# A change to a kernel

A Trainium2 kernel in raw Bass. Each change is traced through the code before it is run; then its result is given, and at the end why.

## The inputs

From the reference program:

~~~python
D_MODEL = 1024
BATCH = 1
SEQ = 128
DEPTH = 2
DEC_BATCH = 1
DEC_SEQ = 256
PAST_LEN = 128
GRID_W = 64
ROPE_BASE = 10000.0
DIFF_HEADS = 4
DIFF_DH = 64
DIFF_WIDTH = DIFF_HEADS * 2 * DIFF_DH
POOL_GROUPS = 4
POOL_WIDTH = D_MODEL - DIFF_WIDTH
POOL_GC = POOL_WIDTH // POOL_GROUPS
POOL_WINDOWS = (2, 4, 8, 16)
Q_BLOCK = 128
W_IN_A = 3 * DIFF_WIDTH + POOL_WIDTH
MLSTM_HEADS = 8
MLSTM_DH = D_MODEL // MLSTM_HEADS
MLSTM_CHUNK = 64
N_GATES = 4
W_IN_C = 4 * D_MODEL + N_GATES * MLSTM_HEADS
D_FF = 2816
N_EXPERTS = 8
TOP_K = 2
D_FF_EXPERT = 1792
LN_EPS = 1e-5
kernel_name = "diffattn_pool_mlstm_moe_prefix_dit_step"
~~~

The reference program's inputs, by name, type and shape:

~~~text
x_prompt: float32 [1, 128, 1024]
x_sample: float32 [1, 256, 1024]
c: float32 [1, 1024]
cache_k: float32 [1, 1, 4, 128, 128]
cache_v: float32 [1, 1, 4, 128, 128]
state_C: float32 [1, 1, 2, 8, 128, 128]
state_n: float32 [1, 1, 2, 8, 128]
state_m: float32 [1, 1, 2, 8]
c_ctx: float32 [1024]
ada_w: float32 [2, 1024, 6144]
ada_b: float32 [2, 6144]
ln_g: float32 [2, 2, 1024]
ln_b: float32 [2, 2, 1024]
w_in_a: float32 [1, 1024, 2048]
diff_lambda: float32 [1, 4, 64]
diff_norm_g: float32 [1, 128]
pool_w: float32 [1, 4, 128, 128]
pool_scale: float32 [1, 512]
w_out_a: float32 [1, 1024, 1024]
ffn_w_gu: float32 [1, 1024, 5632]
ffn_w_down: float32 [1, 2816, 1024]
w_in_c: float32 [1, 1024, 4128]
b_gates_c: float32 [1, 32]
mlstm_norm_g: float32 [1, 1024]
w_out_c: float32 [1, 1024, 1024]
router_w: float32 [1, 1024, 8]
router_b: float32 [1, 8]
moe_w_gu: float32 [1, 8, 1024, 3584]
moe_w_down: float32 [1, 8, 1792, 1024]
~~~

## The kernel

This version passes the check below. Parts that the changes do not touch are left out, as marked.

~~~python
import math
from contextlib import ExitStack
import numpy as np
import concourse.bass as bass
from concourse import mybir
D = 1024
KT = D // 128
T = 384
TT = T // 128
HA = 4
HM = 8
FF = 2816
FC = FF // 128
NE = 8
FE = 1792
MC = FE // 256
NBMAX = (2 * T + NE * 127) // 128
ALPHA = 4.0 ** 0.25
EPS = 1e-5
# ... lines 20 to 24 left out
RING = 6
# ... lines 26 to 36 left out
assert sum(1 for x in INC_ORDER if x[0] == "a") == KT * (LATE[1] - LATE[0])
U_INC_N = U_INC_T + len(INC_ORDER)
U_OUTC = U_INC_N + KT
U_MOE = U_OUTC + KT
ADA_UNITS = {FIRST: [U_ADA_FIRST + i for i in range(KT * (FIRST[1] - FIRST[0]))],
             EARLY: [U_ADA_EARLY + i for i in range(KT * (EARLY[1] - EARLY[0]))],
# ... lines 43 to 48 stand in the diff
def constants():
    p = np.arange(128)
    cols = {}
    cols["ident"] = np.eye(128)
# ... lines 53 to 75 left out
    cols["small"] = np.tile(np.array([EPS, 1.0, 0.0]), (128, 1))
# ... lines 77 to 81 left out
    def pool(n_tokens):
        m = np.zeros((4, n_tokens, n_tokens), np.float32)
        for g, w in enumerate(WINDOWS):
            for to in range(n_tokens):
                lo, hi = max(to - w // 2, 0), min(to + w // 2 - 1, n_tokens - 1)
# ... lines 87 to 99 left out
        self.eng, self.sem, self.base, self.n = eng, sem, 0, 0
    def step(self, ins):
        ins.then_inc(self.sem, 1)
        self.n += 1
        self.eng.wait_ge(self.sem, self.base + self.n)
def backbone_step(nc, a, out, scr):
# ... lines 106 to 108 left out
    with ctx:
        def sb(name, shape, dt=f32):
            return ctx.enter_context(nc.sbuf_tensor(name, shape, dt))
        def sem(name):
            return ctx.enter_context(nc.semaphore(name))
        raw = sb("raw", [128, RING, 1024])
        whi = sb("whi", [128, RING, 1024], f32r)
        wlo = sb("wlo", [128, RING, 1024], f32r)
        X = sb("X", [128, TT, D])
# ... lines 118 to 123 left out
        cr = sb("cr", [128, 3, 128], f32r)
# ... lines 125 to 142 left out
        ctl = sb("ctl", [1, 17], i32)
        slot_u = sb("slot_u", [128, TT, 2], u32)
        wts = sb("wts", [128, TT, 2])
# ... lines 146 to 148 left out
        def C(name, parts=128, lo=0, n=None):
            o, w = CAT[name]
            n = w - lo if n is None else n
            return cst[0:parts, o + lo:o + lo + n]
# ... lines 153 to 165 left out
        lng = area([128, D], 9216)
        lnb = area([128, D])
# ... lines 168 to 200 left out
        E = area([128, 2, 512])
# ... lines 202 to 226 left out
        bb = area([128, 4, NE])
# ... lines 228 to 235 left out
        Yg = area([128, TT, 2, D], 3072)
        PS = ctx.enter_context(nc.psum_tensor("PS", [128, 8, 512], f32))
        raw_full = [sem(f"raw_full{r}") for r in range(RING)]
        hi_made = sem("hi_made")
        lo_made = sem("lo_made")
        unit_used = sem("unit_used")
# ... lines 242 to 301 left out
        normed = sem("normed")
        x_done = sem("x_done")
        ln_in = sem("ln_in")
# ... lines 305 to 342 left out
        def stream(sp, first, last):
            for n in range(first, last):
                if n >= RING:
                    sp.wait_ge(lo_made, n - RING + 1)
                src = source(n)
# ... lines 348 to 350 left out
                sp.dma_start(dst, src).then_inc(raw_full[n % RING], 16)
        class Splits:
            def __init__(self, eng, upper):
                self.eng, self.upper, self.n = eng, upper, 0
            def upto(self, last):
                while self.n <= min(last, U_MOE - 1):
                    n, s = self.n, self.n % RING
                    if self.upper:
                        if n >= RING:
                            self.eng.wait_ge(unit_used, n - RING + 1)
                        self.eng.wait_ge(raw_full[s], 16 * (n // RING + 1))
                        self.eng.activation(whi[:, s, :], raw[:, s, :], ACT.Copy).then_inc(hi_made, 1)
                    else:
                        self.eng.wait_ge(hi_made, n + 1)
                        self.eng.tensor_tensor(wlo[:, s, :], raw[:, s, :], whi[:, s, :].bitcast(f32),
                                               ALU.subtract).then_inc(lo_made, 1)
                    self.n += 1
        def t_product(pe, n, w):
# ... lines 369 to 372 left out
            pe.wait_ge(lo_made, n + 1)
# ... lines 374 to 378 left out
            last.then_inc(unit_used, 1)
        def n_product(pe, n, sh, sl, first, final):
            s = n % RING
            pe.wait_ge(lo_made, n + 1)
# ... lines 383 to 388 left out
            last.then_inc(unit_used, 1)
        def pe_ada_vectors(pe):
# ... lines 391 to 393 left out
            pe.transpose(PS[:, 4, 64:128], lnrow, C("ident", 64, 0, 64)).then_inc(crow_t, 1)
# ... lines 395 to 417 left out
        def pe_ada_unit(s, q, k, n):
# ... lines 419 to 421 left out
            pe.wait_ge(lo_made, n + 1)
# ... lines 423 to 426 left out
            last.then_inc(unit_used, 1)
# ... lines 428 to 448 left out
        def act_ada_unit(s, q, k, n):
            act = s.eng
            act.wait_ge(unit_used, n + 1)
            if k == KT - 1:
# ... lines 453 to 457 left out
                act.activation(arow[0:4, :].rearrange("p (a n) -> p a n", a=2), PS[0:4, s.acc:s.acc + 2, :],
                               ACT.Copy).then_inc(arow_made, 1)
            s.sp_.upto(n + RING)
        def act_ada_after(s, q, k):
            if q % 3 == 2 and 2 <= k <= 5:
                grp, half = (k - 2) // 2, (k - 2) % 2
                s.eng.wait_ge(gate_spread, 4 * sum(1 for x in GATES if x < q) + k - 1)
                s.eng.activation(gate_bc[:, (q % 6) // 3, grp, 512 * half:512 * half + 512], PS[:, s.spr, :],
                                 ACT.Copy).then_inc(gate_made, 1)
# ... lines 467 to 500 left out
        def pe_turn(pe, st):
            for t in range(TT):
# ... lines 503 to 506 left out
                else:
                    pe.wait_ge(normed, TT * (st - 1) + t + 1)
# ... lines 509 to 512 left out
        def act_turn_tile(act, st, t, parts=True):
# ... lines 514 to 518 left out
            for i in range(KT):
                last = act.activation(H32[:, i, 128 * t:128 * t + 128],
                                      PS[:, 2 * t + i // 4, 128 * (i % 4):128 * (i % 4) + 128], ACT.Identity,
                                      bias=modc[:, 2 * sub, i, grp:grp + 1], scale=modc[:, 2 * sub + 1, i, grp:grp + 1])
# ... lines 523 to 527 left out
        def dve_turn_tile(dve, st, t):
            dve.wait_ge(hh_made, TT * st + t + 1)
            dve.tensor_tensor(Hl[:, :, 128 * t:128 * t + 128], H32[:, :, 128 * t:128 * t + 128],
                              Hh[:, :, 128 * t:128 * t + 128].bitcast(f32), ALU.subtract).then_inc(hl_made, 1)
        def dve_norm_sum(dve, ch, st, t, src):
# ... lines 533 to 536 left out
            if st:
                dve.wait_ge(x_done, TT * (st - 1) + t + 1)
# ... lines 539 to 544 left out
        def dve_norm_scale(dve, st, t):
            dve.wait_ge(rstd_made, TT * st + t + 1)
            dve.tensor_scalar(X[:, t, :], X[:, t, :], mv[:, t, 0:1], rstd[:, t:t + 1],
                              ALU.subtract, ALU.mult).then_inc(normed, 1)
        def dve_norm(dve, ch, st, ready, turn=True, from_=None):
            src = from_ or (lambda t: PS[:, 2 * t:2 * t + 2, :])
# ... lines 551 to 560 left out
        def act_rstd(act, ch, st, t):
            act.wait_ge(var_made, TT * st + t + 1)
            ch.step(act.activation(rstd[:, t:t + 1], mv[:, t, 1:2], ACT.Ln, bias=C("small", 128, 0, 1)))
            act.activation(rstd[:, t:t + 1], rstd[:, t:t + 1], ACT.Exp, scale=-0.5).then_inc(rstd_made, 1)
        def act_norm(act, ch, st, turn=True, parts=True):
# ... lines 566 to 576 left out
        def pool_norm_load(pool, st):
            if st:
                pool.wait_ge(x_done, TT * st)
            for i, (dst, name) in enumerate(((lng, "ln_g"), (lnb, "ln_b"))):
                pool.dma_start(dst, a[name][st // 2, st % 2:st % 2 + 1, :].to_broadcast([128, D])
# ... lines 582 to 588 stand in the diff
                    pool.wait_ge(normed, TT * st + t + 1)
                ch.step(pool.tensor_tensor(X[:, t, :], X[:, t, :], lng, ALU.mult))
                pool.tensor_tensor(X[:, t, :], X[:, t, :], lnb, ALU.add).then_inc(x_done, 1)
        def pe_mixer0(pe):
# ... lines 593 to 602 left out
            for h in range(HA):
                pe.matmul(PS[:, h, 0:256], C("rot"), qT[:, h, 128:T], start=True, stop=True)
                pe.matmul(PS[:, h, 256:512], C("rot"), kT[:, h, 128:T], start=True, stop=True).then_inc(rot_made, 1)
            pe.wait_ge(att_loaded, 64)
            for h in range(HA):
                last = pe.transpose(PS[:, 4, 128 * h:128 * h + 128], ck[:, h, :], C("ident"))
            last.then_inc(ck_turned, 1)
            for h in range(HA):
                last = pe.transpose(PS[:, 5, 128 * h:128 * h + 128], kT[:, h, 0:128], C("ident"))
# ... lines 612 to 685 left out
        def act_mixer0(act, ch, sp_):
            for m in range(8):
                act.wait_ge(unit_used, U_INA_T + m + 1)
                b, freed, _ = b67(W_INA + m)
                act.activation((qT if m < 4 else kT)[:, m % 4, :], PS[:, b, 0:T], ACT.Copy).then_inc(freed, 1)
                sp_.upto(U_INA_T + m + RING)
            sp_.upto(U_ADA_EARLY - 1)
            act.wait_ge(unit_used, U_ADA_EARLY)
            for t in range(TT):
                act.activation(Vn[:, t, :], PS[:, 2 * t, :], ACT.Copy).then_inc(v_made, 1)
            sp_.upto(U_ADA_EARLY + RING - 1)
            act.wait_ge(ck_turned, 1)
            act.activation(ckT.rearrange("p h n -> p (h n)"), PS[:, 4, :], ACT.Copy).then_inc(ck_copied, 1)
            act.wait_ge(ck_turned, 2)
            act.activation(kn.rearrange("p h n -> p (h n)"), PS[:, 5, :], ACT.Copy).then_inc(ck_copied, 1)
            for g_ in range(5):
                if g_ < 4:
# ... lines 703 to 705 left out
                    act.activation(pT, PS[:, 6 + g_ % 2, 0:T], ACT.Copy).then_inc(pool_c, 1)
                if g_:
                    act.wait_ge(pool_s, g_)
                    act.activation(Hh[:, 3 + g_, :], o32[:, (g_ - 1) % 2, :], ACT.Copy).then_inc(pool_hi, 1)
            log_exp(act)
            ada = Ada(act, "act", sp_, EARLY)
            for i in range(NU + 3):
                if i < NU:
# ... lines 714 to 717 left out
                    for j in range(2):
                        act.activation(pr[:, r, j, 0:nk], PS[:, j, 0:nk], ACT.Exp, scale=0.125,
                                       bias=att[:, r, 2 + j:3 + j], accum_out=att[:, r, 4 + j:5 + j]).then_inc(ex_made, 1)
                if 0 <= i - 1 < NU:
# ... lines 722 to 726 left out
                    act.activation(aT[:, u % 2, 0:nk], PS[:, 2, 0:nk], ACT.Copy).then_inc(at_made, 1)
                if 0 <= i - 2 < NU:
# ... lines 729 to 735 left out
                    ch.step(act.activation(att[:, r, 9:10], att[:, r, 8:9], ACT.Ln, scale=1.0 / 128,
                                           bias=C("small", 128, 0, 1)))
                    act.activation(att[:, r, 10:11], att[:, r, 9:10], ACT.Exp, scale=-0.5).then_inc(o_sq, 1)
                if 0 <= i - 3 < NU:
# ... lines 740 to 746 left out
                    ch.step(act.activation(o32[:, r, 0:128], PS[:, 4, 0:128], ACT.Identity,
                                           scale=ngc[:, 0:1], bias=C("small", 128, 2, 1)))
                    act.activation(Hh[:, h, 128 * qt:128 * qt + 128], o32[:, r, 0:128], ACT.Copy).then_inc(o_hi, 1)
                ada.units(ADA_EARLY_AT[i])
            ada.finish()
        def dve_mixer0(dve, ch, sp_):
# ... lines 753 to 755 left out
            dve.wait_ge(unit_used, U_ADA_EARLY)
# ... lines 757 to 761 left out
            for h in range(HA):
# ... lines 763 to 767 left out
                dve.tensor_tensor(x, x, tmp, ALU.add).then_inc(roped, 1)
                dve.wait_ge(roped, h + 1)
            for g_ in range(4):
# ... lines 771 to 774 left out
                dve.tensor_tensor(Hl[:, 4 + g_, :], o32[:, g_ % 2, :], Hh[:, 4 + g_, :].bitcast(f32),
                                  ALU.subtract).then_inc(pool_lo, 1)
            ada = Ada(dve, "dve", sp_, EARLY, ch)
            for i in range(NU + 3):
                if i < NU:
# ... lines 780 to 787 left out
                    dve.scalar_tensor_tensor(pr[:, r, 0, 0:nk], pr[:, r, 1, 0:nk], att[:, r, 7:8],
                                             pr[:, r, 0, 0:nk], ALU.mult, ALU.add).then_inc(mix_made, 1)
# ... lines 790 to 795 left out
                if 0 <= i - 3 < NU:
# ... lines 797 to 799 left out
                    dve.tensor_tensor(Hl[:, h, 128 * qt:128 * qt + 128], o32[:, r, 0:128],
                                      Hh[:, h, 128 * qt:128 * qt + 128].bitcast(f32), ALU.subtract).then_inc(o_lo, 1)
# ... lines 802 to 818 left out
        def act_ffn(act, ch, sp_):
            for c in range(FC):
                act.wait_ge(unit_used, FFN_AT["g", c] + 1)
# ... lines 822 to 828 left out
                act.activation(gu_h[:, c % 2, :], ftmp[:, c % 2, :], ACT.Copy).then_inc(guh_made, 1)
                sp_.upto(FFN_AT["u", c] + RING)
            sp_.upto(FFN_AT["d", FC - 1] + RING)
        def dve_ffn(dve, ch, sp_):
            for c in range(FC):
                sp_.upto(FFN_AT["g", c] + RING)
                dve.wait_ge(unit_used, FFN_AT["u", c] + 1)
# ... lines 836 to 840 left out
                dve.tensor_tensor(gu_l[:, c % 2, :], ftmp[:, c % 2, :], gu_h[:, c % 2, :].bitcast(f32),
                                  ALU.subtract).then_inc(gul_made, 1)
# ... lines 843 to 862 left out
        e_made = sem("e_made")
# ... lines 864 to 870 left out
        rd_done = sem("rd_done")
# ... lines 872 to 892 left out
        def pe_mixer1(pe):
# ... lines 894 to 911 left out
            for i, (x, t) in enumerate(rows):
                last = pe.transpose(PS[:, 3, 16 * i:16 * i + 16], x[:, 128 * t:128 * t + 128], C("ident", 16, 0, 16))
# ... lines 914 to 919 left out
            for i in range(NM + 3):
                if i < NM:
                    h, d, r = unit(i)
                    if d == 0:
# ... lines 924 to 929 left out
                        else:
                            pe.wait_ge(p_done, i)
                        pe.matmul(PS[:, 0, 0:128], kM[:, h, 0:128], qM[:, h, 0:128], start=True, stop=True)
                        pe.matmul(PS[:, 0, 128:T], kM[:, h, 128:256], qM[:, h, 128:T], start=True, stop=True)
                        pe.matmul(PS[:, 1, 0:256], kM[:, h, 256:T], qM[:, h, 128:T], start=True, stop=True
                                  ).then_inc(st_made, 1)
                    if i >= 1:
                        pe.wait_ge(e_made, i)
                    row = cr[0:16, 0, r:r + 1].to_broadcast([16, 128])
                    spans = ((0, 384, 0), (384, 512, 256)) if d == 0 else ((0, 256, 0), (256, 512, 128))
                    for lo, hi, tok in spans:
                        for part in (nmh, nml):
                            pe.matmul(PS[:, 2, lo:hi], row, part[:, tok:tok + hi - lo],
                                      start=(lo == 0 and part is nmh), stop=False, skip_group_check=True)
                    for lo in (0, 128, 384):
                        last = pe.matmul(PS[:, 2, lo:lo + 128], cr[:, 0, :], cr[:, 1 + d, :],
                                         start=False, stop=(lo == 384), skip_group_check=True)
                    last.then_inc(d_made, 1)
                    if i >= 1:
                        pe.wait_ge(qw_made, i)
                    pe.matmul(PS[:, 4, 0:256], row, wih, start=True, stop=False)
                    pe.matmul(PS[:, 4, 0:256], row, wil, start=False, stop=True).then_inc(wb_made, 1)
                if 0 <= i - 1 < NM:
                    u = i - 1
                    h, d, r = unit(u)
                    pe.wait_ge(p_done, u + 1)
                    pe.wait_ge(cn_in[d], 16 * (h + 1))
                    pe.wait_ge(cn_col, u + 1)
                    if u >= 1:
                        pe.wait_ge(rd_done, u)
                    P_ = E[:, u % 2, :]
                    b = 3
                    spans = (((0, 0, 0),), ((128, 1, 0),), ((256, 1, 1), (384, 2, 1))) if d == 0 else \
                        (((0, 0, 0),), ((128, 1, 0), (256, 2, 0)), ((384, 2, 1),))
                    for t in range(TT):
                        dst = PS[:, b, 129 * t:129 * t + 129]
                        for j, (col, key, _) in enumerate(spans[t]):
                            last = pe.matmul(dst, P_[:, col:col + 128], V1[:, key, h, :], start=(j == 0),
# ... lines 968 to 977 left out
                if i < NM and i % 2 == 0:
# ... lines 979 to 981 left out
                    pe.transpose(PS[:, 7, 0:128], kM[:, h, 0:128], C("ident")).then_inc(km_turned, 1)
                if i >= 3 and i % 2 == 1:
# ... lines 984 to 986 left out
                    for t in range(TT):
                        last = pe.transpose(PS[:, 7, 128 * t:128 * t + 128], hn[:, t, :], C("ident"))
                    last.then_inc(ht_turned, 1)
            pe.wait_ge(ht_made, HM)
            pe.transpose(PS[0:16, 7, 0:128], nfin, C("ident")).then_inc(nf_turned, 1)
        def act_rows_a(act, ch):
            act.wait_ge(gates_mm, 1)
            act.activation(g[0], PS[0:16, 4, 0:T], ACT.Identity, bias=bgi[:, 0:1]).then_inc(gi_made, 1)
        def act_rows_b(act, ch):
            act.wait_ge(nab_made, 1)
            ch.step(act.activation(g[2], g[2], ACT.Exp))
            act.activation(g[2], g[2], ACT.Ln, bias=C("small", 16, 1, 1)).then_inc(soft_made, 1)
        def act_rows_c(act, ch):
            act.wait_ge(rows_made, 1)
            act.activation(g[4], g[3], ACT.Exp, scale=-1.0).then_inc(rows_exp, 1)
            act.activation(wint, g[2][:, 128:T], ACT.Exp, scale=-1.0, bias=m0c[:, 0:1]).then_inc(rows_exp, 1)
            act.activation(g[5][:, 0:128], g[0][:, 0:128], ACT.Exp, bias=gm[:, 1:2]).then_inc(rows_exp, 1)
            act.activation(nmh, negM, ACT.Copy).then_inc(minus_hi, 1)
            act.wait_ge(rows_exp, 2)
            act.activation(wih, wint, ACT.Copy).then_inc(minus_hi, 1)
# ... lines 1007 to 1040 left out
        def act_mixer1(act, ch, sp_):
            act_rows_a(act, ch)
            ada = Ada(act, "act", sp_, LATE)
            for i, (kind, m) in enumerate(INC_ORDER):
# ... lines 1045 to 1047 left out
                act.wait_ge(unit_used, U_INC_T + i + 1)
# ... lines 1049 to 1052 left out
                else:
                    act.activation(dst, PS[:, b, 0:T], ACT.Copy, scale=(1.0, SCL)[m // 8]).then_inc(freed, 1)
# ... lines 1055 to 1062 left out
            act.wait_ge(unit_used, U_OUTC)
            act.wait_ge(x_done, 2 * TT)
            for t in range(TT):
                act.activation(V1[:, t, 0:4, 0:128], PS[:, 2 * t, :].rearrange("p (h n) -> p h n", h=4),
                               ACT.Copy).then_inc(v1_act, 1)
# ... lines 1068 to 1070 left out
            for i in range(NM + 3):
                if i < NM:
                    h, d, r = unit(i)
                    act.wait_ge(d_made, i + 1)
                    if i >= 2:
                        act.wait_ge(num_made, i - 1)
                    for t, lo, hi in KEYS[d]:
                        last = act.activation(E[:, i % 2, lo:hi], PS[:, 2, lo:hi], ACT.Exp,
                                              bias=nat[:, t, r:r + 1])
                    last.then_inc(e_made, 1)
                if 0 <= i - 1 < NM:
                    u = i - 1
                    h, d, r = unit(u)
                    act.wait_ge(c_made, u + 1)
                    if u >= 2:
                        act.wait_ge(c_out[d], 16 * h)
                    act.activation(Co[:, d, 0:128], PS[:, 7, 0:128], ACT.Copy)
                    act.activation(nfin[:, r:r + 1], PS[:, 7, 128:129], ACT.Copy).then_inc(co_made, 1)
                if i >= 2 and i % 2 == 0 and i // 2 <= HM:
                    h = i // 2 - 1
                    act.wait_ge(hvar, h + 1)
                    ch.step(act.activation(hrs, hmv[:, :, 1], ACT.Ln, bias=C("small", 128, 0, 1)))
                    act.activation(hrs, hrs, ACT.Exp, scale=-0.5).then_inc(hrstd, 1)
                if i >= 3 and i % 2 == 1:
                    h = (i - 3) // 2
                    act.wait_ge(ht_made, h + 1)
                    act.activation(Hh[:, h, :], ht, ACT.Copy).then_inc(mh_hi, 1)
            act.wait_ge(nf_turned, 1)
            act.activation(nfT, PS[0:16, 7, 0:128], ACT.Copy).then_inc(nf_made, 1)
        def dve_mixer1(dve, ch, sp_):
# ... lines 1101 to 1106 left out
            for src, hi, lo in ((negM, nmh, nml), (wint, wih, wil)):
                dve.wait_ge(minus_hi, 2)
                dve.tensor_tensor(lo, src, hi.bitcast(f32), ALU.subtract).then_inc(minus_lo, 1)
# ... lines 1110 to 1112 left out
            dve.wait_ge(unit_used, U_OUTC)
            dve.wait_ge(x_done, 2 * TT)
# ... lines 1115 to 1119 left out
            for i in range(NM + 3):
                if i < NM:
# ... lines 1122 to 1127 left out
                    dve.wait_ge(e_made, i + 1)
                    e = E[:, i % 2, :]
# ... lines 1130 to 1138 left out
                        dve.tensor_scalar(kw[:, 0, :], PS[:, 7, 0:128], nat[:, 6, h:h + 1], None, ALU.mult)
                        dve.tensor_scalar(kw[:, 1, :], PS[:, 7, 0:128], nat[:, 6, 8 + h:9 + h], None,
                                          ALU.mult).then_inc(kw_made, 1)
                if 0 <= i - 1 < NM:
                    u = i - 1
                    h, d, r = unit(u)
                    dve.wait_ge(num_made, u + 1)
                    num = PS[:, 3, 0:387].rearrange("p (t n) -> p t n", t=TT)
                    den = rd[:, d, :].unsqueeze(2)
                    ch.step(dve.tensor_scalar(den, num[:, :, 128:129], -1.0, None, ALU.mult))
                    ch.step(dve.tensor_tensor(den, den, num[:, :, 128:129], ALU.max))
                    ch.step(dve.tensor_tensor(den, den, nat[:, 3:6, r:r + 1], ALU.max))
                    ch.step(dve.reciprocal(den, den))
                    rb = den.to_broadcast([128, TT, 128])
                    if d == 0:
                        dve.tensor_tensor(hs, num[:, :, 0:128], rb, ALU.mult).then_inc(rd_done, 1)
                    else:
# ... lines 1156 to 1158 left out
                        dve.tensor_tensor(ht3, num[:, :, 0:128], rb, ALU.mult).then_inc(rd_done, 1)
                        dve.wait_ge(rd_done, u + 1)
                        ch.step(dve.tensor_tensor(hs, hs, ht3, ALU.add))
# ... lines 1162 to 1170 left out
                        for t in range(TT):
                            last = dve.tensor_scalar(hn[:, t, :], hs[:, t, :], hmv[:, t, 0:1], hrs[:, t:t + 1],
                                                     ALU.subtract, ALU.mult)
                        last.then_inc(hn_made, 1)
                if i >= 3 and i % 2 == 1:
# ... lines 1176 to 1180 left out
                    dve.tensor_tensor(Hl[:, h, :], ht, Hh[:, h, :].bitcast(f32), ALU.subtract).then_inc(mh_lo, 1)
# ... lines 1182 to 1189 left out
        def pool_mixer1(pool, ch):
            pool.wait_ge(gates_mm, 1)
            pool.wait_ge(x_done, 2 * TT)
# ... lines 1193 to 1205 left out
            for u in range(NM):
                h, d, r = unit(u)
                pool.wait_ge(co_made, u + 1)
                pool.dma_start(out["C"][0, 0, d, h], Co[:, d, 0:128]).then_inc(c_out[d], 16)
# ... lines 1210 to 1229 left out
        eguh_made = sem("eguh_made")
        egul_made = sem("egul_made")
        y_made = sem("y_made")
        yb_free = sem("yb_free")
# ... lines 1234 to 1239 stand in the diff
            E_ORDER += [("gu", c, q) for q in range(4)]
            if c < MC - 1:
                E_ORDER += [("dn", c - 1, q) for q in range(2)]
        E_ORDER += [("dn", c, q) for c in (MC - 2, MC - 1) for q in range(2)]
        assert len(E_ORDER) == UB
        FILLS = [sum(1 for n in range(U_MOE) if n % RING == s) for s in range(RING)]
        def pe_route(pe):
            for t in range(TT):
                pe.wait_ge(h32_made, 3 * TT + t + 1)
                for k in range(KT):
                    last = pe.matmul(PS[:, 0, NE * t:NE * t + NE], H32[:, k, 128 * t:128 * t + 128], rwt[:, k, :],
                                     start=(k == 0), stop=(k == KT - 1))
            last.then_inc(logit_made, 1)
            for i in range(6):
                t, half = i // 2, i % 2
                for k in range(4):
                    last = pe.transpose(PS[:, 2 + i, 128 * k:128 * k + 128],
                                        H32[:, 4 * half + k, 128 * t:128 * t + 128], C("ident"))
                last.then_inc(hn_turned, 1)
            pe.wait_ge(chosen, 1)
            for t in range(TT):
                for j in range(t + 1):
                    pe.matmul(PS[:, 1, NE * t:NE * t + NE], C("strict" if j == t else "ones"), asum[:, j, :],
                              start=(j == 0), stop=(j == t))
            for j in range(TT):
                last = pe.matmul(PS[:, 1, 3 * NE:4 * NE], C("ones"), asum[:, j, :], start=(j == 0), stop=(j == TT - 1))
            last.then_inc(rank_made, 1)
        def act_route(act, ch):
            for i in range(6):
                t, half = i // 2, i % 2
                act.wait_ge(hn_turned, i + 1)
                act.activation(Hn[:, t, 512 * half:512 * half + 512], PS[:, 2 + i, :], ACT.Copy).then_inc(hn_copied, 1)
            act.wait_ge(gap_made, 1)
            act.activation(e2[:, :, 1:2], e2[:, :, 0:1], ACT.Exp).then_inc(gap_exp, 1)
        def dve_route(dve, ch):
            bc3 = lambda x: x.unsqueeze(1).to_broadcast([128, TT, NE])
            dve.wait_ge(logit_made, 1)
            ch.step(dve.tensor_tensor(lg, PS[:, 0, 0:3 * NE].rearrange("p (t e) -> p t e", t=TT), bc3(rbb[:, :]),
                                      ALU.add))
# ... lines 1279 to 1281 left out
            dve.tensor_tensor(e2[:, :, 0:1], top8[:, :, 1:2], top8[:, :, 0:1], ALU.subtract).then_inc(gap_made, 1)
# ... lines 1283 to 1286 left out
            for kk in range(2):
                for t in range(TT):
                    last = dve.tensor_scalar(oh[:, kk, t, :], C("iota8"), idxf[:, t, kk:kk + 1], None, ALU.is_equal)
            ch.step(last)
            dve.tensor_tensor(asum, oh[:, 0], oh[:, 1], ALU.add).then_inc(chosen, 1)
            dve.wait_ge(gap_exp, 1)
            ch.step(dve.tensor_scalar(wts[:, :, 1:2], e2[:, :, 1:2], 1.0, None, ALU.add))
            ch.step(dve.reciprocal(wts[:, :, 0:1], wts[:, :, 1:2]))
            ch.step(dve.tensor_tensor(wts[:, :, 1:2], wts[:, :, 0:1], e2[:, :, 1:2], ALU.mult))
            dve.wait_ge(rank_made, 1)
            ch.step(dve.tensor_copy(bb[:, 0, :], PS[:, 1, 3 * NE:4 * NE]))
# ... lines 1298 to 1303 stand in the diff
            ch.step(dve.scalar_tensor_tensor(rk, bc3(bb[:, 3, :]), 128.0,
                                             PS[:, 1, 0:3 * NE].rearrange("p (t e) -> p t e", t=TT), ALU.mult, ALU.add))
            for kk in range(2):
                last = dve.tensor_tensor(wk[:, kk], oh[:, kk], rk, ALU.mult)
            ch.step(last)
            for kk in range(2):
                last = dve.tensor_reduce(slf[:, :, kk:kk + 1], wk[:, kk], AX.X, ALU.add)
            ch.step(last)
            dve.tensor_copy(slot_u[:, :, :], slf)
            ch.step(dve.tensor_tensor(eid, C("iota16", 1).unsqueeze(2).to_broadcast([1, 16, NE]),
                                      bb[0:1, 2, :].unsqueeze(1).to_broadcast([1, 16, NE]), ALU.is_ge))
            ch.step(dve.tensor_reduce(ctl_f[0:1, 1:17].unsqueeze(2), eid, AX.X, ALU.add))
            ch.step(dve.tensor_scalar(ctl_f[0:1, 1:17], ctl_f[0:1, 1:17], float(NE - 1), None, ALU.min))
            ch.step(dve.tensor_copy(ctl_f[0:1, 0:1], bb[0:1, 2, NE - 1:NE]))
            dve.tensor_copy(ctl[:, :], ctl_f[:, :]).then_inc(slots_made, 1)
        def blocks(eng):
# ... lines 1320 to 1326 stand in the diff
                if kind == "gu":
                    for side in range(2):
                        src = a["moe_w_gu"][0, bass.ds(e, 1), 256 * q:256 * q + 256,
                                            FE * side + 256 * c:FE * side + 256 * c + 256]
                        dst = raw[:, s, :].rearrange("p (k n) -> p k n", k=2)[:, :, 256 * side:256 * side + 256]
                        yield dst, src.rearrange("a (k p) n -> p (a k) n", p=128)
# ... lines 1333 to 1343 stand in the diff
                for w in range(UB):
                    v = w + RING
                    sp.wait_ge(lo_made, j * UB + (U_MOE + w + 1))
                    for dst, src in load(e if v < UB else en, v % UB):
                        sp.dma_start(dst, src).then_inc(raw_full[v % RING], 16)
        def full_value(v):
            s = v % RING
            per = [32 if E_ORDER[x][0] == "gu" else 16 for x in range(UB)]
# ... lines 1352 to 1365 stand in the diff
                    act.activation(Hh[:, 4 * b:4 * b + 4, 0:128],
                                   PS[:, 4 + b, :].rearrange("p (k n) -> p k n", k=4), ACT.Copy).then_inc(hsh_made, 1)
# ... lines 1368 to 1380 stand in the diff
                            tokens(j + 1)
                    if kind == "gu" and q == 1 and c >= 1:
                        product_hi(c - 1, j)
                    if kind == "dn" and q == 0 and c == MC - 2:
                        product_hi(MC - 1, j)
                act.wait_ge(yb_free, j + 1)
# ... lines 1387 to 1397 stand in the diff
                    dve.tensor_tensor(Hl[:, 4 * b:4 * b + 4, 0:128],
                                      PS[:, 4 + b, :].rearrange("p (k n) -> p k n", k=4),
                                      Hh[:, 4 * b:4 * b + 4, 0:128].bitcast(f32), ALU.subtract).then_inc(hsl_made, 1)
            def product_lo(c, j):
# ... lines 1402 to 1413 stand in the diff
                                          ALU.mult).then_inc(eprod_made, 1)
                        if c == MC - 1:
                            tokens(j + 1)
# ... lines 1417 to 1420 left out
        def pe_experts(pe):
            nb = blocks(pe)
            def turn_tokens(j):
                pe.wait_ge(tok_in, j * 16 + 16)
                for k in range(KT):
                    last = pe.transpose(PS[:, 4 + k // 4, 128 * (k % 4):128 * (k % 4) + 128],
                                        hsn[:, 128 * k:128 * k + 128], C("ident"))
                last.then_inc(tok_turned, 1)
            def turn_product(c, j):
                pe.wait_ge(eprod_made, j * MC + (c + 1))
                for r in range(2):
                    last = pe.transpose(PS[:, 6 + c % 2, 128 * r:128 * r + 128],
                                        gp[:, c % 2, 128 * r:128 * r + 128], C("ident"))
                last.then_inc(etr_made, 1)
            pe.wait_ge(hn_copied, 6)
            turn_tokens(0)
            with pe.Fori(0, nb) as j:
                for w, (kind, c, q) in enumerate(E_ORDER):
                    s = w % RING
                    if w == 0:
                        pe.wait_ge(hsl_made, 2 * j + 2)
                    if kind == "dn" and q == 0:
                        pe.wait_ge(egul_made, j * MC + (c + 1))
                    pe.wait_ge(lo_made, j * UB + (U_MOE + w + 1))
                    if kind == "gu":
                        for k in range(2):
                            h, l = Hh[:, 2 * q + k, 0:128], Hl[:, 2 * q + k, 0:128]
                            for lhs, wt in ((h, whi), (h, wlo), (l, whi)):
                                last = pe.matmul(PS[:, c % 2, :], lhs, wt[:, s, 512 * k:512 * k + 512],
                                                 start=(q == 0 and k == 0 and lhs is h and wt is whi),
                                                 stop=(q == 3 and k == 1 and lhs is l))
                    else:
                        h, l = (x[:, c % 2, 128 * q:128 * q + 128] for x in (gu_h, gu_l))
                        for lhs, wt in ((h, whi), (h, wlo), (l, whi)):
                            for half in range(2):
                                last = pe.matmul(PS[:, 2 + half, :], lhs, wt[:, s, 512 * half:512 * half + 512],
                                                 start=(c == 0 and q == 0 and lhs is h and wt is whi),
                                                 stop=(c == MC - 1 and q == 1 and lhs is l))
                    last.then_inc(unit_used, 1)
# ... lines 1460 to 1465 left out
        def pool_experts(pool, ch):
            pool.wait_ge(hn_copied, 6)
            nb = blocks(pool)
            pool.wait_ge(zeroed, 16 * (NBMAX + 1))
            for t in range(TT):
                for kk in range(2):
                    pool.indirect_dma_start(scr["tok"], bass.IndirectOffsetOnAxis(ap=slot_u[:, t, kk:kk + 1], axis=0),
                                            Hn[:, t, :], None).then_inc(scattered, 16)
            pool.wait_ge(scattered, 96)
            pool.dma_start(hsn, scr["tok"][0:128, :]).then_inc(tok_in, 16)
            pool.sem_inc(yb_free, 1)
            with pool.Fori(0, nb) as j:
                pool.wait_ge(tok_turned, j + 1)
                pool.sem_inc(pool_pass, 1)
                pool.dma_start(hsn, scr["tok"][bass.ds(j * 128 + 128, 128), :]).then_inc(tok_in, 16)
                pool.wait_ge(y_made, j + 1)
                pool.sem_inc(pool_pass, 1)
                pool.dma_start(scr["tok"][bass.ds(j * 128, 128), :], yb).then_inc(y_out, 16)
                pool.wait_ge(y_out, j * 16 + 16)
                pool.sem_inc(yb_free, 1)
            pool.wait_ge(tok_turned, nb + 1)
            pool.sem_inc(pool_pass, 1)
            for t in range(TT):
                for kk in range(2):
# ... lines 1490 to 1498 stand in the diff
            return Yg[:, t, 0, :].rearrange("p (a n) -> p a n", a=2)
# ... lines 1500 to 1523 stand in the diff
            pool.wait_ge(c_out[0], 16 * HM)
            pool.wait_ge(c_out[1], 16 * HM)
            pool.wait_ge(m_out, 32)
# ... lines 1527 to 1543 left out
        def _(sp):
            sp.dma_start(crow[0:8, :], a["c"][0, :].rearrange("(k p) -> k p", p=128)).then_inc(cst_loaded, 16)
            sp.dma_start(crow[8:16, :], a["c_ctx"].rearrange("(k p) -> k p", p=128)).then_inc(cst_loaded, 16)
            sp.dma_start(crow[16:20, :], a["pool_scale"][0].rearrange("(k p) -> k p", p=128)).then_inc(cst_loaded, 16)
            sp.dma_start(crow[20:28, :], a["mlstm_norm_g"][0].rearrange("(k p) -> k p", p=128)).then_inc(cst_loaded, 16)
            sp.dma_start(crow[28:29, :], a["diff_norm_g"]).then_inc(cst_loaded, 16)
# ... lines 1550 to 1552 left out
            sp.dma_start(cst[:, :], a["const"]).then_inc(cst_loaded, 16)
            stream(sp, 0, 2 * RING)
            sp.dma_start(X[:, 0, :], a["x_prompt"][0]).then_inc(x_loaded, 16)
            for t in range(2):
                sp.dma_start(X[:, 1 + t, :], a["x_sample"][0, 128 * t:128 * t + 128, :]).then_inc(x_loaded, 16)
# ... lines 1558 to 1560 left out
        def _(act):
# ... lines 1562 to 1564 left out
            act.dma_start(rbb[:, :], a["router_b"][0:1, :].to_broadcast([128, NE])).then_inc(par_loaded, 16)
# ... lines 1566 to 1576 left out
            act.activation(pcol[:, :], PS[:, 4, 16:29], ACT.Copy).then_inc(cc_made, 1)
# ... lines 1578 to 1581 left out
            act.activation(adaw[:, :, 0:4:2], ccol.rearrange("p (g k) -> p k g", g=2), ACT.Copy).then_inc(adaw_hi, 1)
# ... lines 1583 to 1587 left out
            act.activation(lams[0:1, 2:4], lams[0:1, 0:2], ACT.Exp).then_inc(lam_exp, 1)
# ... lines 1589 to 1598 left out
        def _(dve):
# ... lines 1600 to 1605 left out
            dve.tensor_reduce(lams[0:1, 0:2], lq, AX.X, ALU.add).then_inc(lam_part, 1)
# ... lines 1607 to 1609 left out
            dve.tensor_tensor(adaw[:, :, 1:4:2], ccol.rearrange("p (g k) -> p k g", g=2),
                              adaw[:, :, 0:4:2].bitcast(f32), ALU.subtract).then_inc(adaw_lo, 1)
# ... lines 1612 to 1614 left out
            dve.tensor_scalar(lams[0:1, 1:2], lams[0:1, 0:1], -LAM_INIT, None, ALU.add).then_inc(lam_row, 1)
# ... lines 1616 to 1624 left out
            dve_norm(dve, ch, 0, lambda: dve.wait_ge(unit_used, U_FFN))
            dve_ffn(dve, ch, sp_)
            dve_norm(dve, ch, 1, lambda: dve.wait_ge(unit_used, U_INC_T))
            tail_dve(dve, ch, sp_)
        @block.gpsimd
        def _(pool):
# ... lines 1631 to 1648 left out
            for j in range(NBMAX + 1):
                pool.dma_start(scr["tok"][128 * j:128 * j + 128, :], zero).then_inc(zeroed, 16)
            pool.wait_ge(zeroed, 16 * (NBMAX + 1))
# ... lines 1652 to 1656 left out
        def _(pe):
            pe_ada_vectors(pe)
            pe.wait_ge(lam_row, 1)
            pe.matmul(PS[:, 5, 0:1], C("ones", 1), lams[0:1, 1:2], start=True, stop=True).then_inc(lam_bc, 1)
# ... lines 1661 to 1688 left out
    scr = {n: nc.dram_tensor(f"scr_{n}", (128 * (NBMAX + 1), D), mybir.dt.float32).ap() for n in ("tok",)}
# ... lines 1690 to 1692 left out
~~~

## The check

Each version is built for the chip and then run in the instruction-level simulator with its race detector on. The run must end, and the outputs must be finite and agree with the reference within bounds. A version can fail by a data race, a semaphore race, a deadlock, NaN or inf, wrong values, a read of memory that it has not written, or a refusal by the build. The simulator fills memory that was never written with NaN and refuses most reads of bytes that still belong to an earlier tile.

## Change 1, to the kernel above

~~~diff
--- before.py
+++ after.py
@@ -43,6 +43,7 @@
              LATE: [U_INC_T + i for i, x in enumerate(INC_ORDER) if x[0] == "a"]}
 UB = 6 * MC
 assert UB % RING == 0
+assert 1 + (2 * T + (NE - 1) * 127) // 128 <= NBMAX
 W_INA = 0
 W_FFN = W_INA + 8
 W_INC = W_FFN + 2 * FC
@@ -582,7 +583,7 @@
                                ).then_inc(ln_in, 16)
         def pool_norm(pool, ch, st):
             pool.wait_ge(ln_in, 32 * (st + 1))
-            for t in range(TT):
+            for t in range(TT if st < 3 else TT - 1):
                 if st < 3:
                     pool.wait_ge(turned, TT * (st + 1) + t + 1)
                 else:
@@ -1234,6 +1235,7 @@
         y_out = sem("y_out")
         y_back = [sem(f"y_back{t}") for t in range(TT)]
         y_mixed = sem("y_mixed")
+        x_last = sem("x_last")
         pool_pass = sem("pool_pass")
         E_ORDER = [("gu", 0, q) for q in range(4)]
         for c in range(1, MC):
@@ -1298,6 +1300,7 @@
             ch.step(dve.tensor_scalar(bb[:, 1, :], bb[:, 0, :], 0.0, None, ALU.is_gt))
             for least in (128.0, 256.0):
                 ch.step(dve.scalar_tensor_tensor(bb[:, 1, :], bb[:, 0, :], least, bb[:, 1, :], ALU.is_gt, ALU.add))
+            ch.step(dve.tensor_scalar(bb[:, 1, 0:1], bb[:, 1, 0:1], 1.0, None, ALU.max))
             ch.step(dve.tensor_tensor_scan(bb[:, 2, :], C("small", 128, 1, 1).to_broadcast([128, NE]), bb[:, 1, :],
                                            0.0, ALU.mult, ALU.add))
             ch.step(dve.tensor_tensor(bb[:, 3, :], bb[:, 2, :], bb[:, 1, :], ALU.subtract))
@@ -1320,7 +1323,6 @@
             eng.wait_ge(slots_made, 1)
             return eng.value_load(ctl[0:1, 0:1], min_val=1, max_val=NBMAX)
         def sp_experts(sp):
-            nb = blocks(sp)
             def load(e, v):
                 kind, c, q = E_ORDER[v]
                 s = v % RING
@@ -1333,11 +1335,11 @@
                 else:
                     row = 256 * c + 128 * q
                     yield raw[:, s, :], a["moe_w_down"][0, bass.ds(e, 1), row:row + 128, :].rearrange("a p n -> p (a n)")
-            e0 = sp.value_load(ctl[0:1, 1:2], min_val=0, max_val=NE - 1)
-            sp.wait_ge(lo_made, U_MOE)
             for v in range(RING):
-                for dst, src in load(e0, v):
+                sp.wait_ge(lo_made, U_MOE - RING + v + 1)
+                for dst, src in load(0, v):
                     sp.dma_start(dst, src).then_inc(raw_full[v % RING], 16)
+            nb = blocks(sp)
             with sp.Fori(0, nb) as j:
                 e = sp.value_load(ctl[0:1, bass.ds(j + 1, 1)], min_val=0, max_val=NE - 1)
                 en = sp.value_load(ctl[0:1, bass.ds(j + 2, 1)], min_val=0, max_val=NE - 1)
@@ -1352,14 +1354,19 @@
             total = sum(per[x] for x in range(UB) if x % RING == s)
             here = sum(per[x] for x in range(v % UB + 1) if x % RING == s)
             return 16 * FILLS[s] + here + (total if v >= UB else 0), total
+        def act_unit_hi(act, v, j=None):
+            s = v % RING
+            first, per = full_value(v)
+            if j is None:
+                act.wait_ge(unit_used, U_MOE - RING + v + 1)
+            act.wait_ge(raw_full[s], j * per + first if j is not None else first)
+            act.activation(whi[:, s, :], raw[:, s, :], ACT.Copy).then_inc(hi_made, 1)
+        def dve_unit_lo(dve, v, j=None):
+            s = v % RING
+            dve.wait_ge(hi_made, j * UB + (U_MOE + v + 1) if j is not None else U_MOE + v + 1)
+            dve.tensor_tensor(wlo[:, s, :], raw[:, s, :], whi[:, s, :].bitcast(f32), ALU.subtract).then_inc(lo_made, 1)
         def act_experts(act):
             nb = blocks(act)
-            act.wait_ge(unit_used, U_MOE)
-            def hi(v, j):
-                s = v % RING
-                first, per = full_value(v)
-                act.wait_ge(raw_full[s], j * per + first if j is not None else first)
-                act.activation(whi[:, s, :], raw[:, s, :], ACT.Copy).then_inc(hi_made, 1)
             def tokens(j):
                 act.wait_ge(tok_turned, j + 1)
                 for b in range(2):
@@ -1368,13 +1375,11 @@
             def product_hi(c, j):
                 act.wait_ge(etr_made, j * MC + (c + 1))
                 act.activation(gu_h[:, c % 2, 0:256], PS[:, 6 + c % 2, 0:256], ACT.Copy).then_inc(eguh_made, 1)
-            for v in range(RING):
-                hi(v, None)
             tokens(0)
             with act.Fori(0, nb) as j:
                 for w, (kind, c, q) in enumerate(E_ORDER):
                     act.wait_ge(unit_used, j * UB + (U_MOE + w + 1))
-                    hi(w + RING, j)
+                    act_unit_hi(act, w + RING, j)
                     if kind == "gu" and q == 3:
                         act.activation(gp[:, c % 2, 0:256], PS[:, c % 2, 0:256], ACT.Silu).then_inc(esilu_made, 1)
                         if c == MC - 1:
@@ -1387,11 +1392,6 @@
                 act.activation(yb.rearrange("p (a n) -> p a n", a=2), PS[:, 2:4, :], ACT.Copy).then_inc(y_made, 1)
         def dve_experts(dve):
             nb = blocks(dve)
-            def lo(v, j):
-                s = v % RING
-                dve.wait_ge(hi_made, j * UB + (U_MOE + v + 1) if j is not None else U_MOE + v + 1)
-                dve.tensor_tensor(wlo[:, s, :], raw[:, s, :], whi[:, s, :].bitcast(f32),
-                                  ALU.subtract).then_inc(lo_made, 1)
             def tokens(j):
                 for b in range(2):
                     dve.wait_ge(hsh_made, 2 * j + (b + 1))
@@ -1402,12 +1402,10 @@
                 dve.wait_ge(eguh_made, j * MC + (c + 1))
                 dve.tensor_tensor(gu_l[:, c % 2, 0:256], PS[:, 6 + c % 2, 0:256],
                                   gu_h[:, c % 2, 0:256].bitcast(f32), ALU.subtract).then_inc(egul_made, 1)
-            for v in range(RING):
-                lo(v, None)
             tokens(0)
             with dve.Fori(0, nb) as j:
                 for w, (kind, c, q) in enumerate(E_ORDER):
-                    lo(w + RING, j)
+                    dve_unit_lo(dve, w + RING, j)
                     if kind == "gu" and q == 3:
                         dve.wait_ge(esilu_made, j * MC + (c + 1))
                         dve.tensor_tensor(gp[:, c % 2, 0:256], gp[:, c % 2, 0:256], PS[:, c % 2, 256:512],
@@ -1490,9 +1488,11 @@
                     pool.indirect_dma_start(Yg[:, t, kk, :], None, scr["tok"],
                                             bass.IndirectOffsetOnAxis(ap=slot_u[:, t, kk:kk + 1], axis=0)
                                             ).then_inc(y_back[t], 16)
+        def act_weight(act, t):
+            act.wait_ge(y_back[t], 32)
+            act.activation(Yg[:, t, 0, :], Yg[:, t, 0, :], ACT.Identity, scale=wts[:, t, 0:1],
+                           bias=C("small", 128, 2, 1)).then_inc(y_mixed, 1)
         def mixed(dve, ch, t):
-            dve.wait_ge(y_back[t], 32)
-            dve.tensor_scalar(Yg[:, t, 0, :], Yg[:, t, 0, :], wts[:, t, 0:1], None, ALU.mult).then_inc(y_mixed, 1)
             dve.wait_ge(y_mixed, t + 1)
             ch.step(dve.scalar_tensor_tensor(Yg[:, t, 0, :], Yg[:, t, 1, :], wts[:, t, 1:2], Yg[:, t, 0, :],
                                              ALU.mult, ALU.add))
@@ -1500,24 +1500,39 @@
         def tail_sp(sp):
             sp_experts(sp)
             for t in range(TT):
-                sp.wait_ge(x_done, 3 * TT + t + 1)
+                if t < TT - 1:
+                    sp.wait_ge(x_done, 3 * TT + t + 1)
+                else:
+                    sp.wait_ge(x_last, 1)
                 dst = out["yp"][0] if t == 0 else out["ys"][0, 128 * (t - 1):128 * t, :]
                 sp.dma_start(dst, X[:, t, :]).then_inc(x_out, 16)
             sp.wait_ge(x_out, 48)
         def tail_act(act, ch, sp_):
             act_mixer1(act, ch, sp_)
             sp_.upto(U_MOE - 1)
+            for v in range(RING - 1):
+                act_unit_hi(act, v)
             act_norm(act, ch, 2, parts=False)
+            act_unit_hi(act, RING - 1)
             act_route(act, ch)
             act_experts(act)
+            for t in range(TT):
+                act_weight(act, t)
             act_norm(act, ch, 3, turn=False)
         def tail_dve(dve, ch, sp_):
             dve_mixer1(dve, ch, sp_)
             sp_.upto(U_MOE - 1)
+            for v in range(RING - 1):
+                dve_unit_lo(dve, v)
             dve_norm(dve, ch, 2, lambda: dve.wait_ge(unit_used, U_MOE), turn=False)
+            dve_unit_lo(dve, RING - 1)
             dve_route(dve, ch)
             dve_experts(dve)
             dve_norm(dve, ch, 3, lambda: None, turn=False, from_=lambda t: mixed(dve, ch, t))
+            dve.wait_ge(ln_in, 32 * 4)
+            dve.wait_ge(normed, 4 * TT)
+            ch.step(dve.tensor_tensor(X[:, TT - 1, :], X[:, TT - 1, :], lng, ALU.mult))
+            dve.tensor_tensor(X[:, TT - 1, :], X[:, TT - 1, :], lnb, ALU.add).then_inc(x_last, 1)
         def tail_pool(pool, ch):
             pool_ada(pool, LATE)
             pool_mixer1(pool, ch)
~~~

### Trace

1. The hunks, in order.
- New assert on `NBMAX`.
- `pool_norm` skips tile 2 when `st == 3`: `X[:, 2]`, `x_done`.
- New semaphore `x_last`.
- `dve_route` raises `bb[:, 1, 0:1]` to at least 1: `nb`, slots, `ctl`.
- `sp_experts`: the first `RING` loads use expert 0 and wait per slot on `lo_made`; `blocks(sp)` moves after them: `raw`, `raw_full`.
- `hi`/`lo` become `act_unit_hi`/`dve_unit_lo`; the single `unit_used >= U_MOE` wait becomes one per slot: `whi`, `wlo`.
- The first product of `mixed` moves to ScalarE as `act_weight`: `Yg`, `wts`, `y_back`, `y_mixed`.
- `tail_sp` waits on `x_last` for tile 2.
- `tail_act`/`tail_dve` split units 0..4 before norm 2 and unit 5 after it; DVE applies `lng`, `lnb` to tile 2.

2. The assert. `NBMAX = (768 + 1016)//128 = 13`. The new term is `1 + (768 + 889)//128 = 1 + 12 = 13`, and 13 <= 13 holds. With a forced block `nb` stays within `max_val=NBMAX`, and the prefetch at `j*128 + 128` reaches at most row 1791 of 1792.

3. The forced block. The `max` has `ch.step` on both sides, so the in-place read follows the write. If expert 0 has tokens nothing changes. If it has none, `bb[:,1,0] = 1`, the scan gives `bb[:,2,0] = 1`, and every later start moves up one block. `eid` for block 0 counts `0 >= bb[2][e]`, which is zero in both cases, so `ctl[1] = 0` agrees with `load(0, v)`. An empty block reads rows of `scr["tok"]` that the `zeroed` DMAs wrote, and no slot points at its result.

4. SP's early loads. Slot numbering: expert unit v uses `v % 6`, while stream unit n uses `n % 6`. The wait `lo_made >= U_MOE - 6 + v + 1` covers unit `U_MOE - 6 + v`, whose slot is `(U_MOE + v) % 6`. That equals v only if `U_MOE % 6 == 0`. Does it hold? The old code waited for the whole of `U_MOE` and `FILLS` is counted per slot, so it tolerates any remainder. The value has to be formed.

5. `U_MOE` from the printed lines. `U_MOE = U_INC_T + len(INC_ORDER) + 16`. Lines 20 to 24 and 26 to 36 are left out, so the units are counted from their uses, each 128×1024 floats.
- ada: 2 layers × 6 chunks × 8 = 96 units, split over FIRST, EARLY and LATE.
- in_a: `W_IN_A = 2048` columns. `act_mixer0` has 8 transposed units for q and k. v and pool are 1024 columns over 8 k-tiles, 8 units. Total 16.
- out_a: 8.
- FFN: g, u, d × 22 = 66.
- in_c: 4096 columns, 32 units, of which `U_INC_N` holds 8, plus possibly one for the 32 gate columns.
- out_c: 8.

The sum is 96 + 16 + 8 + 66 + 32 + 8 = 226, and 226 % 6 = 4. With a gate unit it is 227, remainder 5. A multiple of 6 would need 222 or 228. The count is an estimate from the shapes, but neither reading gives 0, and of remainders by `RING` the diff shows only the assert `UB % RING == 0`.

6. Following `U_MOE = 226`. The last six stream units are 220..225, in slots 4, 5, 0, 1, 2, 3.
- v=0: waits `lo_made >= 221` (unit 220, slot 4), writes `raw[:, 0]`. The last stream user of slot 0 is unit 222, whose split is covered only by `lo_made >= 223`.
- v=1: waits 222, writes slot 1, whose last user is 223.
- v=3: waits 224, writes slot 3, whose last user is 225.
- v=4, 5: wait 225 and 226, and write slots 4 and 5 (units 220, 221), which are covered.

SP issued the stream DMA of unit 222 after `lo_made >= 217`, and that of unit 225 after `lo_made >= 220`. It then needs only 221 before writing slot 0 again. Nothing orders this write after ACT's read `activation(whi[:, s, :], raw[:, s, :])` of unit 222, after DVE's subtract on the same `raw`, or after the completion of unit 222's own DMA. The Trainium skill, DMA: Bandwidth & Descriptors, states that two DMAs on one queue are not ordered without a completion wait. With 227 the slots are 5, 0, 1, 2, 3, 4: v=0 waits for unit 221 (`lo_made >= 222`) and overwrites unit 222's slot, which is the same fault.

7. Race on memory or on the semaphore? The new DMA also increments `raw_full[0]`, on which ACT waits for `16*(222//6 + 1)`. If unit 222's DMA were still in flight, its count could be filled by the new increments. SP has no wait that implies unit 222 landed, because `lo_made >= 221` implies only `hi_made >= 221`. The semaphore ambiguity and the write-after-write therefore arise from the same instruction. The unordered write to `raw[:, 0]` against ACT's and DVE's reads holds on every schedule.

8. ACT's early splits. `act_unit_hi(act, 0)` waits `unit_used >= 221` and writes `whi[:, 0]`, which PE still reads for unit 222 until `unit_used` reaches 223. This is a second unordered pair with the same offset, and `wlo[:, 0]` follows it through `hi_made >= 227`. It comes after SP's load, since it waits on `raw_full[0]` for that load. Had `U_MOE` been a multiple of 6, these waits would match the slots exactly.

9. Deadlock in the reordering. ACT's units 0..4 need `unit_used` up to `U_MOE - 1`, which needs only stream splits that are already issued, plus SP loads that need `lo_made <= U_MOE - 1`. DVE's `dve_unit_lo` needs `hi_made` up to `U_MOE + 5`, which ACT gives before `act_norm`. Unit 5 follows the norm on both engines. SP no longer waits for `slots_made` first, so no cycle forms.

10. `act_weight`. It waits `y_back[t] >= 32`. `wts` was written under `ch.step` before `slots_made`, which ACT waited on in `blocks`. `mixed` waits `y_mixed >= t + 1`, and ACT increments in order. All three calls precede `act_norm(3)` and depend only on pool's gathers. The pointer scale and the zero bias have the same form as the `o32` activation, fp32 in SBUF.

11. The last tile. `x_done` ends at 11. SP waits for 10 and 11, then `x_last`. DVE waits `ln_in >= 128`, the value pool uses at `st = 3`, and `normed >= 12`, which covers its own scale of tile 2. `ch.step` orders the multiply before the add. Pool only reads `lng` and `lnb` meanwhile. Lines 1527 to 1543 are left out.

12. Weighing. Steps 2, 3 and 9 to 11 close. The riskiest access is SP's early write to `raw[:, v]`, followed by ACT's write to `whi[:, v]`. Both are safe only if `U_MOE % 6 == 0`, and the count in step 5 gives 226 or 227. The exact constant is not printed, so the result carries some doubt, and `raw_full[0]` could be flagged at the same point. The forecast is a data race on ring slot 0.

Verdict before the run: it fails with a data race (chance of passing: 17 in 100).

### Result

The version failed with a data race.

~~~text
RaceCondition: Single-core race (core 0)
WRITE(raw) without proper synchronization with prior op READ(raw) which is Activation instruction #557, but this WRITE is only synchronized with Activation instructions through #555. The current op is SDMA packets on HWDGE queue of SP (qSPDynamicHW) engines 0,1,2,3,4,5,6,7,8,9,10,11,12,13,14,15 (#237 on engine 0).
Prior Instruction I-2502 : ACT Activation wait:S[raw_full0]>=608 out=[dt.float32r@whi_set:[[6144, 128], [1, 1024]]] in=[dt.float32@raw_set:[[6144, 128], [1, 1024]], 0, 1, 0] func=ActivationFunctionType.Copy  update:S[hi_made]++1
Current Instruction I-510 :  SP DMACopy wait:S[lo_made]>=221 out=[dt.float32@raw_set:[[6144, 128], [512, 2], [1, 256]]] in=[dt.float32@in_moe_w_gu_set:[[3584, 128], [458752, 2], [1, 256]]] queue=qSPDynamicHW mode=Copy oob_is_err=True cce_op=AluOpType.bypass single_packet=False ant_dge_precooked=True  update:S[raw_full0]+=16
~~~

## Trying a fix

Step 6 found it. The DMA's `lo_made>=221` gives `U_MOE = 226`; Activation I-2502, at `raw_full0>=608 = 16*38`, reads unit 222 in slot 0. SP needs 223 there. Step 8's `unit_used` wait has the same offset, so both need each slot's own last stream unit.

~~~diff
--- before.py
+++ after.py
@@ -1246,4 +1246,5 @@
         assert len(E_ORDER) == UB
         FILLS = [sum(1 for n in range(U_MOE) if n % RING == s) for s in range(RING)]
+        FREED = [max(n for n in range(U_MOE) if n % RING == s) + 1 for s in range(RING)]
         def pe_route(pe):
             for t in range(TT):
@@ -1337,5 +1338,5 @@
                     yield raw[:, s, :], a["moe_w_down"][0, bass.ds(e, 1), row:row + 128, :].rearrange("a p n -> p (a n)")
             for v in range(RING):
-                sp.wait_ge(lo_made, U_MOE - RING + v + 1)
+                sp.wait_ge(lo_made, FREED[v])
                 for dst, src in load(0, v):
                     sp.dma_start(dst, src).then_inc(raw_full[v % RING], 16)
@@ -1359,5 +1360,5 @@
             first, per = full_value(v)
             if j is None:
-                act.wait_ge(unit_used, U_MOE - RING + v + 1)
+                act.wait_ge(unit_used, FREED[v])
             act.wait_ge(raw_full[s], j * per + first if j is not None else first)
             act.activation(whi[:, s, :], raw[:, s, :], ACT.Copy).then_inc(hi_made, 1)
~~~

`FREED` is 223, 224, 225, 226, 221, 222, so each early load follows both reads of its slot, and each early `whi` write follows PE's last use; `wlo` follows through `hi_made`. ACT now needs `unit_used` 226 before norm 2, which needs only stream splits already made. Counts of `raw_full` stay. The remaining risk is a fault the first one hid, such as a left-out wait for `x_done` 12 or an ordering gap around `act_weight`. Chance of passing: 85 in 100.

The patched version passed the check.

The pass confirms the waits as patched: the fault is cured, with the early loads and splits kept. Neither the `unit_used` edit nor the `lo_made` edit was run alone, and nothing was run on a chip. Slots 4 and 5 are free at 221 and 222, yet the loop over v takes them after slot 3's wait for 226. The feared left-out wait for `x_done` 12 did not show.

## Why change 1 failed

The rule comes from the code: a ring slot may be refilled only after `lo_made` covers that slot's last user, and its `whi` half may be rewritten only after `unit_used` does. Before the change, `sp.wait_ge(lo_made, U_MOE)` and `act.wait_ge(unit_used, U_MOE)` covered every slot, whatever the remainder of `U_MOE`.

A chip would be exposed too (not run): SP waits neither for unit 222's load nor for its split before the expert load, and the two DMAs have no completion wait between them, so that split could read expert weights.

The trace in hindsight. Steps 4 and 6 decided it, and both hold: step 4 found that the per-slot wait needs `U_MOE % 6 == 0`, and step 6 named the write to slot 0 against unit 222's read.

Step 5 rested on left-out lines and estimated the count from shapes. The message settles the total at 226, not 227; it does not show the individual terms. Of the two faults in step 7, the message reports the write to `raw`, not the `raw_full[0]` wait. Step 8's `whi` race is not in the message, and the patched version mends it along with the first, so no run shows it separately. Step 11 also rested partly on left-out lines; the patched version's pass agrees with it.

To carry over. When a wait for a whole ring is narrowed to one wait per slot, compute which slot each waited count frees and compare it with the slot written. Where a second phase restarts its slot index at 0, a wait that counts the first phase's units in order matches the slots only if that phase's unit count is a multiple of the ring size.
